# A change to a kernel

A Trainium2 kernel in Tile. Each change is traced through the code before it is run; then its result is given, and at the end why.

## The inputs

From the reference program:

~~~python
D_MODEL = 1024
BATCH = 1
SEQ = 1024
DEPTH = 2
N_EVEN = (DEPTH + 1) // 2
N_ODD = DEPTH // 2
LRU_WIDTH = D_MODEL // 2
LRU_HEADS = 8
LRU_HEAD_DIM = LRU_WIDTH // LRU_HEADS
LRU_CONV = 4
LRU_C = 8.0
LRU_MIN_RAD = 0.9
LRU_MAX_RAD = 0.999
SC_WIDTH = D_MODEL // 2
SC_CONV = 3
EVEN_IN = 2 * LRU_WIDTH + 3 * SC_WIDTH
SGU_WIDTH = D_MODEL // 2
SGU_HEADS = 8
SGU_HEAD_DIM = SGU_WIDTH // SGU_HEADS
CHUNK = 128
FOX_HEADS = 8
FOX_HEAD_DIM = 64
FOX_WIDTH = FOX_HEADS * FOX_HEAD_DIM
Q_BLOCK = 128
ODD_IN = 2 * SGU_WIDTH + 3 * FOX_WIDTH + FOX_HEADS
D_FF = 2816
FFN_CONV = 3
EPS = 1e-6
kernel_name = "hybrid_rglru_shortconv_sgu_fox_block"
_drawn_inputs = setup_inputs
def setup_inputs(seed: int = 0) -> dict:
    key = jax.random.key(seed)
    ks = jax.random.split(key, 32)
    f32 = jnp.float32
    def dense(k, shape, fan_in):
        return jax.random.normal(k, shape, f32) * fan_in ** -0.5
    def gain(k, shape):
        return 1.0 + 0.05 * jax.random.normal(k, shape, f32)
    def bias(k, shape):
        return 0.1 * jax.random.normal(k, shape, f32)
    a_c = jax.random.uniform(ks[9], (N_EVEN, LRU_WIDTH), f32, LRU_MIN_RAD, LRU_MAX_RAD)
    s_base = a_c ** (1.0 / LRU_C)
    lru_lambda = jnp.log(s_base) - jnp.log1p(-s_base)
    return {
        "x": jax.random.normal(ks[0], (BATCH, SEQ, D_MODEL), f32),
        "mix0_norm": gain(ks[1], (N_EVEN, D_MODEL)),
        "mix0_w_in": dense(ks[2], (N_EVEN, D_MODEL, EVEN_IN), D_MODEL),
        "lru_conv_w": dense(ks[3], (N_EVEN, LRU_CONV, LRU_WIDTH), LRU_CONV),
        "lru_conv_b": bias(ks[4], (N_EVEN, LRU_WIDTH)),
        "lru_wa": dense(ks[5], (N_EVEN, LRU_HEADS, LRU_HEAD_DIM, LRU_HEAD_DIM), LRU_HEAD_DIM),
        "lru_ba": bias(ks[6], (N_EVEN, LRU_WIDTH)),
        "lru_wx": dense(ks[7], (N_EVEN, LRU_HEADS, LRU_HEAD_DIM, LRU_HEAD_DIM), LRU_HEAD_DIM),
        "lru_bx": bias(ks[8], (N_EVEN, LRU_WIDTH)),
        "lru_lambda": lru_lambda,
        "sconv_w": dense(ks[10], (N_EVEN, SC_CONV, SC_WIDTH), SC_CONV),
        "sconv_b": bias(ks[11], (N_EVEN, SC_WIDTH)),
        "mix0_w_out": dense(ks[12], (N_EVEN, LRU_WIDTH + SC_WIDTH, D_MODEL), LRU_WIDTH + SC_WIDTH),
        "mix1_norm": gain(ks[13], (N_ODD, D_MODEL)),
        "mix1_w_in": dense(ks[14], (N_ODD, D_MODEL, ODD_IN), D_MODEL),
        "sgu_norm": gain(ks[15], (N_ODD, SGU_WIDTH)),
        "sgu_w": dense(ks[16], (N_ODD, SGU_HEADS, CHUNK, CHUNK), CHUNK),
        "sgu_b": 1.0 + bias(ks[17], (N_ODD, SGU_HEADS, CHUNK)),
        "fox_bf": bias(ks[18], (N_ODD, FOX_HEADS)),
        "mix1_w_out": dense(ks[19], (N_ODD, SGU_WIDTH + FOX_WIDTH, D_MODEL), SGU_WIDTH + FOX_WIDTH),
        "ffn_norm": gain(ks[20], (DEPTH, D_MODEL)),
        "ffn_up": dense(ks[21], (DEPTH, D_MODEL, 2 * D_FF), D_MODEL),
        "ffn_conv_w": dense(ks[22], (DEPTH, FFN_CONV, 2 * D_FF), FFN_CONV),
        "ffn_conv_b": bias(ks[23], (DEPTH, 2 * D_FF)),
        "ffn_down": dense(ks[24], (DEPTH, D_FF, D_MODEL), D_FF),
        "final_norm": gain(ks[25], (D_MODEL,)),
    }
def setup_inputs(seed=0):
    import zlib
    import numpy as np
    out = dict(_drawn_inputs(seed))
    spreads = {}
    factors = {'lru_ba': 6.802, 'lru_bx': 4.326, 'sgu_norm': 5.299, 'fox_bf': 4.769}
    for name, (base, spread) in spreads.items():
        noise = np.random.default_rng([zlib.crc32(name.encode()), seed]).standard_normal(out[name].shape)
        drawn = base * np.exp(spread * noise) if base else spread * noise
        out[name] = __import__('jax').numpy.asarray(drawn.astype(out[name].dtype))
    for name, factor in factors.items():
        out[name] = (out[name] * factor).astype(out[name].dtype)
    return out
~~~

## The kernel

This version passes the check below. Parts that the changes do not touch are left out, as marked.

~~~python
from contextlib import ExitStack, nullcontext
import concourse.bass as bass
import concourse.tile as tile
from concourse import mybir
from concourse.masks import make_identity
from concourse._compat import with_exitstack
F32 = mybir.dt.float32
F32R = mybir.dt.float32r
AF = mybir.ActivationFunctionType
ALU = mybir.AluOpType
AX = mybir.AxisListType
PSUM = bass.MemoryType.PSUM
DRAM = bass.MemoryType.DRAM
P = 128
T = 1024
H = 512
D = 1024
DC = 8
NH = 8
HD = 64
DFF = 2816
NF = DFF // P
EPS = 1e-6
LEAD = 16
TICK = 5
BANKS = {"S": 2, "pf": 3, "pt": 2, "acc": 1}
LAG = 2
EARLY = 3
NTH = 3
NWST = 2
MARKS = [LEAD, 49, 84, 122, 163, 200, 243, 263, 300]
LRU_C = 8.0
GROUPS = {0: [(0, 8), (8, 6), (14, 8)], 1: [(0, 8), (8, 6), (14, 4), (18, 4)]}
HALF = (slice(0, H), slice(H, T))
START = [(a[0], int(a[1])) for a in "r0 r1 s0 r2 s1 p0 r3 s2 p1 s3 p2 w0 p3".split()]
A_STEPS = ((), (0,), (1,), (2,), (3,), (4,), (5,), (6, 7))
def run(*gens):
    for g in gens:
        for _ in g:
            pass
def weave(main, fill, pace, done=0, stop=None):
    for pos in main:
        want = pace(pos)
        while done < want and fill is not None:
            if next(fill, "end") == "end":
                fill = None
            done += 1
        if stop is not None and pos >= stop:
            break
    if fill is not None:
        run(fill)
class Weights:
    def __init__(self, nc, pool, plan):
        self.nc, self.pool, self.plan = nc, pool, plan
        self.eng = nc.vector
        self.more = None
        self.raw, self.ready = [], {}
        self.n_dma = self.n_conv = self.n_get = self.n_take = 0
        self.n_ring = 0
    def _dma(self):
        n = NWST + (self.more is not None)
        while self.n_dma < min(self.n_conv + n, len(self.plan)):
            key, ap = self.plan[self.n_dma]
            k, m = ap.shape[1], ap.shape[2]
            if self.more is not None and self.n_dma % 3 == 2:
                w = self.more.tile([P, DC, P], F32, tag="wst2", name=f"wst{self.n_dma}")
            else:
                w = self.pool.tile([P, DC, P], F32, tag="wst", bufs=NWST, name=f"wst{self.n_dma}")
            self.nc.sync.dma_start(w[:, :k, :m], ap)
            self.raw.append((w, k, m))
            self.n_dma += 1
    def pair(self):
        n = self.n_ring
        self.n_ring += 1
        if self.more is not None and n % 5 > 2:
            return [self.more.tile([P, DC, P], F32R, tag=t, bufs=2, name=f"{t}x{n}")
                    for t in ("wh2", "wl2")]
        return [self.pool.tile([P, DC, P], F32R, tag=t, bufs=3, name=f"{t}{n}")
                for t in ("wh", "wl")]
    def ahead(self, depth=3, eng=None):
        self._dma()
        while self.n_conv < min(self.n_get + depth, len(self.plan)):
# ... lines 83 to 85 left out
            wh, wl = self.pair()
            self.nc.scalar.copy(wh[:, :k, :m], w[:, :k, :m])
            (eng or self.eng).tensor_tensor(
                wl[:, :k, :m], w[:, :k, :m], wh[:, :k, :m].bitcast(F32), op=ALU.subtract)
# ... lines 90 to 93 left out
    def get(self, key, depth=3):
        assert self.plan[self.n_get][0] == key, (self.plan[self.n_get][0], key)
        self.ahead(depth)
        r = self.ready.pop(self.n_get)
        self.n_get += 1
        return r
    def take(self, key):
        assert self.plan[self.n_take][0] == key + "*", (self.plan[self.n_take][0], key)
        self._dma()
        self.n_take += 1
        return self.raw[self.n_take - 1][0]
    def done(self):
        self.n_conv += 1
        self.n_get += 1
        self._dma()
@with_exitstack
def trunk(ctx: ExitStack, tc: tile.TileContext, x, mix0_norm, mix0_w_in, lru_conv_w, lru_conv_b,
# ... lines 111 to 117 left out
    def win(w, c0):
        return w[0, :, c0:c0 + P].rearrange("(k p) m -> p k m", p=P)
# ... lines 120 to 133 left out
        def dn(h, f0, n):
            for oc in range(DC):
                plan.append((f"{ly}d{h}{f0}{oc}",
                             ffn_down[ly, f0 * P:(f0 + n) * P, oc * P:(oc + 1) * P]
                             .rearrange("(k p) m -> p k m", p=P)))
# ... lines 139 to 151 left out
        def p_sgu(c):
            plan.append((f"1g{c}", win(mix1_w_in, 512 + c * P)))
            plan.append((f"1u{c}", win(mix1_w_in, c * P)))
        def p_qkv(c):
            for i, nm in enumerate("qkv"):
                plan.append((f"1{nm}{c}", win(mix1_w_in, 1024 + 512 * i + c * P)))
# ... lines 158 to 167 left out
    cp = ctx.enter_context(tc.tile_pool(name="const", bufs=1))
    wpool = ctx.enter_context(tc.tile_pool(name="wp", bufs=1))
    tmp = ctx.enter_context(tc.tile_pool(name="tmp", bufs=1))
    dram = ctx.enter_context(tc.tile_pool(name="dr", bufs=1, space=DRAM))
    W = Weights(nc, wpool, plan)
    def t4(name):
        return tmp.tile([P, T], F32, tag="t4", bufs=4, name=name)
    def t2(name):
        return tmp.tile([P, H], F32, tag="t2", bufs=4, name=name)
    def pbig(name):
        return psum["big"].tile([P, T], F32, tag="big", name=name)
    psum = {}
    def open_psum(name):
        psum["one"] = None
        psum["cms"] = [tc.tile_pool(name=f"{t}{name}", bufs=n, space=PSUM)
                       for t, n in (("big", 2), ("sml", 4))]
        psum["big"], psum["sml"] = [cm.__enter__() for cm in psum["cms"]]
    def close_psum():
        for cm in psum["cms"][::-1]:
            cm.__exit__(None, None, None)
    open_psum("a")
    def psml(name):
        if psum["one"]:
            return psum["one"](name)
        return psum["sml"].tile([P, H], F32, tag="sml", name=name)
    eps = cp.tile([P, 1], F32, name="eps")
    dve.memset(eps, EPS)
    junk = cp.tile([P, 1], F32, name="junk")
    act.activation(junk, eps, AF.Abs_reciprocal_sqrt)
    ident = cp.tile([P, P], F32, name="ident")
    make_identity(nc, ident)
    ones = cp.tile([P, P], F32, name="ones")
    pool.memset(ones, 1.0 / D)
    def load_rows(name, groups):
        n = sum(r for _, r in groups)
        raw = t2(f"raw_{name}")[:, :P]
        at, offs = 0, []
        for ap, r in groups:
            nc.sync.dma_start(raw[at:at + r, :], ap)
            offs.append(at)
            at += r
        t = cp.tile([P, n], F32, name=f"par_{name}")
        return t, offs, raw, n
    def turn_rows(t, offs, raw, n):
        ps = psml("pt")
        pe.transpose(ps[:, :n], raw[:n, :], ident[:n, :n])
        dve.tensor_copy(t, ps[:, :n])
        return t
    def r1(ap):
        return ap.rearrange("a (c p) -> (a c) p", p=P)
    AH = cp.tile([P, DC, T], F32R, name="AH")
    AL = cp.tile([P, DC, T], F32R, name="AL")
    st = {"hT": None, "pool": None}
    def open_h(name):
        st["pool"] = tc.tile_pool(name=f"h_{name}", bufs=1, side="right")
        p = st["pool"].__enter__()
        st["hT"] = p.tile([P, DC, T], F32, name=f"hT_{name}")
    def close_h():
        st["pool"].__exit__(None, None, None)
        st["hT"] = None
    hdr = dram.tile([P, DC, T], F32, name="hdr")
    class Norm:
        def __init__(self, half, gcol, name, put=False):
            self.h, self.gcol, self.name = half, gcol, f"{name}{half}"
            self.put = put
            self.hT = st["hT"]
            self.ss = None
        def sq(self, c):
            s = HALF[self.h]
            t = self.ss = (t2(f"ss_{self.name}") if c == 0 else self.ss)
            if c == 0:
                act.activation(t, self.hT[:, c, s], AF.Square)
            else:
                q = t2(f"sq_{self.name}{c}")
                act.activation(q, self.hT[:, c, s], AF.Square)
                dve.tensor_tensor(t, t, q, op=ALU.add)
        def rstd(self):
            ps = psml(f"ms_{self.name}")
            pe.matmul(ps, ones, self.ss, start=True, stop=True)
            r0, q = t2(f"r0_{self.name}"), t2(f"q_{self.name}")
            act.activation(r0, ps, AF.Abs_reciprocal_sqrt, bias=eps)
            dve.scalar_tensor_tensor(q, ps, EPS, r0, op0=ALU.add, op1=ALU.mult)
            dve.scalar_tensor_tensor(q, q, -0.5, r0, op0=ALU.mult, op1=ALU.mult)
            dve.scalar_tensor_tensor(r0, q, 1.5, r0, op0=ALU.add, op1=ALU.mult)
            self.r = r0
        def chunk(self, c, eng=None):
            s = HALF[self.h]
            y = self.hT[:, c, s] if self.put else t2(f"y_{self.name}{c}")
            dve.scalar_tensor_tensor(y, self.hT[:, c, s], self.gcol(c), self.r,
                                     op0=ALU.mult, op1=ALU.mult)
            split(AH[:, c, s], AL[:, c, s], y, eng or (pool if c % 2 else dve))
        def rest(self):
            self.rstd()
            for c in range(DC):
                self.chunk(c, dve)
    def rsqrt_set():
        act.activation(junk, eps, AF.Abs_reciprocal_sqrt)
    def split(h, l, src, eng=None):
        return (act.copy(h, src),
                (eng or dve).tensor_tensor(l, src, h.bitcast(F32), op=ALU.subtract))
    def proj_half(ps, w, s, hook=None):
        wh, wl = w
        for k in range(DC):
            for i, (a, b) in enumerate(((wh, AH), (wh, AL), (wl, AH))):
                pe.matmul(ps, a[:, k], b[:, k, s], start=(k == 0 and i == 0),
                          stop=(k == DC - 1 and i == 2))
            if k == 3 and hook is not None:
                hook()
    def proj(key):
        w = W.get(key)
        ps = pbig(key)
        for s in HALF:
            proj_half(ps[:, s], w, s)
        return ps
    def proj_two(k1, k2, hook=None, between=None):
        w1, w2 = W.get(k1), W.get(k2)
        p1, p2 = pbig(k1), pbig(k2)
        for h, s in enumerate(HALF):
            for p_, w in ((p1, w1), (p2, w2)):
                proj_half(p_[:, s], w, s, hook)
                hook = None
            if h == 0 and between is not None:
                between()
        return p1, p2
    def conv(dst, src, taps, bias):
        n = len(taps)
        act.activation(dst, src, AF.Identity, scale=taps[n - 1], bias=bias)
        for j in range(n - 2, -1, -1):
            dl = n - 1 - j
            dve.scalar_tensor_tensor(dst[:, dl:], src[:, :T - dl], taps[j], dst[:, dl:],
                                     op0=ALU.mult, op1=ALU.add)
    def cols(t, off, n=1):
        return lambda c: t[:, off + c:off + c + 1]
    order = [s for s in ("mix0", "ffn0", "mix1", "ffn1") if s in stages] + ["fin"]
    sp_cm = tc.tile_pool(name="start", bufs=1)
    spl = sp_cm.__enter__()
    g0 = spl.tile([P, D], F32, name="g0")
    xs_, last = [], {}
    class Start:
        def __init__(self, half):
            self.h = half
            self.ss = spl.tile([P, 4, 4], F32, name=f"sss{half}")
        def load(self, tt):
            xt = spl.tile([P, D], F32, tag="x", bufs=5, name=f"x{tt}")
            nc.sync.dma_start(xt, x[tt * P:(tt + 1) * P, :])
            xs_.append(xt)
        def root(self, tt):
            y = t4(f"xn{tt}")
            sm = self.ss[:, tt % 4]
            v, r, q = sm[:, 1:2], sm[:, 2:3], sm[:, 3:4]
            act.activation(y, xs_[tt], AF.Square, accum_out=sm[:, 0:1])
            dve.tensor_scalar(v, sm[:, 0:1], 1.0 / D, EPS, op0=ALU.mult, op1=ALU.add)
            act.activation(r, v, AF.Abs_reciprocal_sqrt)
            dve.tensor_tensor(q, v, r, op=ALU.mult)
            dve.scalar_tensor_tensor(q, q, -0.5, r, op0=ALU.mult, op1=ALU.mult)
            dve.scalar_tensor_tensor(r, q, 1.5, r, op0=ALU.add, op1=ALU.mult)
            return y, r
        def scale(self, tt, y, r):
            dve.scalar_tensor_tensor(y, xs_[tt], r, g0, op0=ALU.mult, op1=ALU.mult)
        def put(self, tt, y):
            for q_ in range(2):
                ps = psml(f"xp{tt}{q_}")
                for i in range(4):
                    c = 4 * q_ + i
                    pe.transpose(ps[:, i * P:(i + 1) * P], y[:, c * P:(c + 1) * P], ident)
                src = ps.rearrange("p (i t) -> p i t", i=4)
                dst = slice(4 * q_, 4 * q_ + 4), slice(tt * P, (tt + 1) * P)
                last["act"] = act.copy(AH[:, dst[0], dst[1]], src)
                last["dve"] = dve.tensor_tensor(
                    AL[:, dst[0], dst[1]], src, AH[:, dst[0], dst[1]].bitcast(F32),
                    op=ALU.subtract)
        def rest(self):
            t0 = 4 * self.h
            if self.h == 0:
                warm = psml("warm")
                for _ in range(12):
                    pe.matmul(warm[:, :P], ident, ident, start=True, stop=True)
            ys = {}
            for op, i in START:
                if op == "r":
                    ys[i] = self.root(t0 + i)
                elif op == "s":
                    self.scale(t0 + i, *ys[i])
                elif op == "p":
                    self.put(t0 + i, ys[i][0])
                elif self.h == 0:
                    W.ahead(1, pool)
            if self.h == 1:
                turn_rows(*par_rows)
                sp_cm.__exit__(None, None, None)
    norm = [Start(0), Start(1)]
    for tt in range(4):
        norm[0].load(tt)
        if tt == 0:
            nc.sync.dma_start(g0, mix0_norm.partition_broadcast(P))
    W._dma()
    par_rows = load_rows("a", [
# ... lines 365 to 373 left out
    for tt in range(4, 8):
        norm[0].load(tt)
    norm[0].rest()
    class Out:
        def __init__(self, ly):
            self.ly = ly
            open_h(f"o{ly}")
            self.hT = st["hT"]
            if ly:
                for s in HALF:
                    for c in range(DC):
                        nc.sync.dma_start(self.hT[:, c, s], hdr[:, c, s])
            g = gcols[order[order.index(f"mix{ly}") + 1]]
            self.norms = [Norm(h, g, f"no{ly}", put=True) for h in range(2)]
        def residual(self, oc):
            xc = t4(f"xc{oc}").rearrange("p (n c) -> p n c", n=DC)
            nc.sync.dma_start(xc, x[:, oc * P:(oc + 1) * P].rearrange("(n p) c -> p n c", p=P))
            for h in range(2):
                ps = psml(f"xr{oc}{h}")
                for i in range(4):
                    pe.transpose(ps[:, i * P:(i + 1) * P], xc[:, 4 * h + i], ident)
                act.copy(self.hT[:, oc, HALF[h]], ps)
        def evict(self, ps, h, oc):
            s, hT = HALF[h], self.hT
            if h == 1 and oc == 0:
                self.norms[0].rstd()
            dve.tensor_tensor(hT[:, oc, s], ps, hT[:, oc, s], op=ALU.add)
            nc.sync.dma_start(hdr[:, oc, s], hT[:, oc, s])
            self.norms[h].sq(oc)
            for c in A_STEPS[oc] if h else ():
                self.norms[0].chunk(c)
        def block(self, h, oc):
            ps = psml(f"op{self.ly}{h}{oc}")
            proj_half(ps, W.get(f"{self.ly}o{h}{oc}"), HALF[h])
            return ps
    def out_proj0(y_rest):
# ... lines 410 to 412 left out
        for oc in range(DC):
            w = W.get(f"0o0{oc}")
            if oc < DC - 1:
                o_.residual(oc + 1)
            ps = psml(f"op00{oc}")
            proj_half(ps, w, HALF[0])
            if oc == 0:
# ... lines 420 to 424 left out
        for oc in range(DC):
            o_.evict(o_.block(1, oc), 1, oc)
        return o_.norms
    cw = {}
    def load_cw(ly):
        w = [ffn_conv_w[ly, k].rearrange("(c p) -> c p", p=P) for k in range(3)]
        b = ffn_conv_b[ly].rearrange("(c p) -> c p", p=P)
        rows = (load_rows(f"c{ly}0", [(w[0], 44), (w[1], 44)]),
                load_rows(f"c{ly}1", [(w[2], 44), (b, 44)]))
        def turn():
            cw[ly] = [turn_rows(*r) for r in rows]
        return turn
    hid = [dram.tile([P, NF, T], F32, name=f"hid{i}") for i in range(2)]
    def ffn(ly, norms):
        after = order[order.index(f"ffn{ly}") + 1]
        taps = [cols(cw[ly][0], 0), cols(cw[ly][0], 44), cols(cw[ly][1], 0)]
        bias = cols(cw[ly][1], 44)
        fp = tc.tile_pool(name=f"ffn{ly}", bufs=1)
        pl = fp.__enter__()
        TH = pl.tile([P, 3, 4, H], F32R, name=f"TH{ly}")
        TL = pl.tile([P, 3, 4, H], F32R, name=f"TL{ly}")
        fd_cm = tc.tile_pool(name=f"fd{ly}", bufs=1)
        fd = fd_cm.__enter__()
        A0, A1 = HALF
        Y = {"11": [t[:, 0:4, A0] for t in (AH, AL)], "21": [t[:, 4:8, A0] for t in (AH, AL)],
# ... lines 450 to 454 left out
        def prep_a(f):
            w = ws[f] = {"g": W.take(f"{ly}g{f}"), "v": W.take(f"{ly}v{f}"), "a": W.pair()}
            split(*w["a"], w["g"])
        def prep_s(f, n):
            w = ws[f]
            g, v = w["g"], w["v"]
            if n == 0:
                s1 = w["s1"] = (t2(f"s1{ly}{f}") if w2[0] is None else
                                w2[0].tile([P, H], F32, tag="s1", bufs=2, name=f"s1{ly}{f}")
                                ).rearrange("p (k m) -> p k m", k=4)
                dve.tensor_tensor(s1, v[:, 0:4], v[:, 4:8], op=ALU.add)
                dve.tensor_tensor(v[:, 0:4], g[:, 0:4], v[:, 0:4], op=ALU.subtract)
            else:
                dve.tensor_tensor(g[:, 0:4], w["s1"], g[:, 0:4], op=ALU.subtract)
                dve.tensor_tensor(g[:, 4:8], g[:, 4:8], g[:, 0:4], op=ALU.subtract)
        def prep_b(f):
            w = ws[f]
            w["b"] = W.pair()
            low = split(*w["b"], w["g"])[1]
            W.done()
            return low
        def prep_c(f):
            w = ws[f]
            w["c"] = W.pair()
            split(*w["c"], w["v"])
            W.done()
        def prep_d(f):
            w = ws[f]
            w["d"] = [fd.tile([P, 4, P], F32R, tag=t, name=f"{t}{ly}{f}") for t in ("dh", "dl")]
            split(*w["d"], w["s1"])
        def prod(ps, x, k0, y, first=True):
            (xh, xl), (yh, yl) = x, Y[y]
            for k in range(4):
                for i, (a, b) in enumerate(((xh, yh), (xh, yl), (xl, yh))):
                    last = pe.matmul(ps, a[:, k0 + k], b[:, k],
                                     start=(first and k == 0 and i == 0),
                                     stop=(k == 3 and i == 2), skip_group_check=True)
            return last
        def t4x(name):
            return w2[0].tile([P, T], F32, tag="t4x", bufs=2, name=name)
        class Tail:
            def __init__(self, f, g, v):
                self.f, self.g, self.v = f, g, v
            def ident(self):
                f, new = self.f, t4x if w2[0] is not None else t4
                self.cg, self.cv = new(f"cg{ly}{f}"), new(f"cv{ly}{f}")
                act.activation(self.cg, self.g, AF.Identity, scale=taps[2](f), bias=bias(f))
                act.activation(self.cv, self.v, AF.Identity, scale=taps[2](NF + f),
                               bias=bias(NF + f))
            def tap(self, dst, src, c, j):
                dl = 2 - j
                dve.scalar_tensor_tensor(dst[:, dl:], src[:, :T - dl], taps[j](c), dst[:, dl:],
                                         op0=ALU.mult, op1=ALU.add)
            def conv_g(self):
                for j in (1, 0):
                    self.tap(self.cg, self.g, self.f, j)
            def silu(self):
                act.activation(self.cg, self.cg, AF.Silu)
            def conv_v(self, j):
                self.tap(self.cv, self.v, NF + self.f, j)
            def end(self):
                dve.tensor_tensor(self.cv, self.cv, self.cg, op=ALU.mult)
                nc.sync.dma_start(hid[ly][:, self.f], self.cv)
            def rest(self):
                self.conv_g()
                self.silu()
                self.conv_v(1)
                self.conv_v(0)
                self.end()
            def whole(self):
                self.ident()
                self.rest()
        p0 = proj_two(f"{ly}g0", f"{ly}v0", norms[1].rest)
        prep_a(1)
        prep_s(1, 0)
        prep_s(1, 1)
        y11, y21, y12, y22 = (st["hT"][:, a, s] for s in HALF
                              for a in (slice(0, 4), slice(4, 8)))
        tt2 = [t4(f"T2{i}{ly}").rearrange("p (k t) -> p k t", k=2) for i in range(2)]
        ks = slice(0, 2), slice(2, 4)
        dve.tensor_tensor(y11, y12, y11, op=ALU.subtract)
        for k, t in zip(ks, tt2):
            dve.tensor_tensor(t, y22[:, k], y11[:, k], op=ALU.subtract)
            t2h, t2l = split(TH[:, 0, k], TL[:, 0, k], t)
        prep_b(1)
        first = [t4(f"{n}0{ly}") for n in "gv"]
        act.copy(first[0], p0[0])
        prep_d(1)
        def tokens(p1):
            with tc.issue_after(t2h.ins), tc.issue_after(t2l.ins):
                _, t1l = split(*Y["1"], y11)
                dve.tensor_tensor(y12[:, ks[0]], y22[:, ks[0]], y12[:, ks[0]], op=ALU.subtract)
            with tc.issue_after(p1.ins), tc.issue_after(t1l.ins):
                dve.tensor_tensor(y12[:, ks[1]], y22[:, ks[1]], y12[:, ks[1]], op=ALU.subtract)
                split(TH[:, 1, ks[0]], TL[:, 1, ks[0]], y12[:, ks[0]])
                prep_c(1)
                split(TH[:, 1, ks[1]], TL[:, 1, ks[1]], y12[:, ks[1]])
                act.copy(first[1], p0[1])
                for k, t in zip(ks, tt2):
                    dve.tensor_tensor(y21[:, k], y21[:, k], t, op=ALU.subtract)
                    _, t4l = split(TH[:, 2, k], TL[:, 2, k], y21[:, k])
            close_h()
            w2_cm = tc.tile_pool(name=f"w2{ly}", bufs=1)
            W.more = w2[0] = w2_cm.__enter__()
            return w2_cm, t4l
        prev = Tail(0, *first)
        slots = [(AH[:, c], AL[:, c]) for c in range(DC)]
        th6, tl6 = (t.rearrange("p a b t -> p (a b t)").rearrange("p (s t) -> p s t", t=T)
                    for t in (TH, TL))
        slots += [(th6[:, c], tl6[:, c]) for c in range(6)]
        def stage(f, slot):
            r = t4(f"hr{ly}{f}")
            nc.sync.dma_start(r, hid[ly][:, f])
            split(*slots[slot], r)
        w = ws[1]
        X, R, YZ = psml(f"X{ly}1"), psml(f"R{ly}1"), pbig(f"YZ{ly}1")
        y_, z_ = YZ[:, HALF[0]], YZ[:, HALF[1]]
        g, v = t4(f"g{ly}1"), t4(f"v{ly}1")
        prod(X, w["a"], 0, "11")
        p1 = t2(f"p1{ly}1")
        w2_cm, t4l = tokens(act.copy(p1, X))
        with tc.issue_after(t4l.ins):
            prep_a(2)
        prod(y_, w["a"], 4, "21")
        dve.tensor_tensor(g[:, HALF[0]], y_, p1, op=ALU.add)
        prod(R, w["b"], 4, "22")
        prod(X, w["b"], 0, "2", False)
        u2 = t2(f"u2{ly}1")
        act.copy(u2, X)
        m5 = prod(z_, w["d"], 0, "1")
        prep_s(2, 0)
        with tc.issue_after(m5.ins):
            prod(X, w["c"], 0, "3", False)
        u3 = t2(f"u3{ly}1")
        act.copy(u3, X)
        prep_s(2, 1)
        prep_d(2)
        dve.tensor_tensor(v[:, HALF[1]], z_, u3, op=ALU.add)
        dve.tensor_tensor(u2, z_, u2, op=ALU.add)
        dve.tensor_tensor(g[:, HALF[1]], R, u2, op=ALU.add)
        b2l = prep_b(2)
        p4 = prod(X, w["c"], 4, "4", False)
        act.copy(v[:, HALF[0]], X)
        with tc.issue_after(b2l.ins):
            prep_c(2)
            prev.whole()
        prev = Tail(1, g, v)
        prev.ident()
        for f in range(2, NF):
            w, nxt = ws.pop(f), f + 1 if f + 1 < NF else None
            X = psml(f"X{ly}{f}")
            YZ = pbig(f"YZ{ly}{f}")
            y_, z_ = YZ[:, HALF[0]], YZ[:, HALF[1]]
            g, v = t4(f"g{ly}{f}"), t4(f"v{ly}{f}")
            with tc.issue_after(p4.ins) if f == 2 else nullcontext():
                prod(X, w["a"], 0, "11")
            p1 = t2(f"p1{ly}{f}")
            act.copy(p1, X)
            if nxt:
                prep_a(nxt)
            prev.conv_g()
            prod(y_, w["a"], 4, "21")
            prev.silu()
            dve.tensor_tensor(g[:, HALF[0]], y_, p1, op=ALU.add)
            prev.conv_v(1)
            prod(X, w["b"], 0, "2", False)
            u2 = t2(f"u2{ly}{f}")
            act.copy(u2, X)
            prev.conv_v(0)
            prev.end()
            prod(z_, w["d"], 0, "1")
            p5 = t2(f"p5{ly}{f}")
            act.copy(p5, z_)
            if nxt:
                prep_s(nxt, 0)
            prod(X, w["c"], 0, "3", False)
            u3 = t2(f"u3{ly}{f}")
            act.copy(u3, X)
            if nxt:
                prep_s(nxt, 1)
                prep_d(nxt)
            else:
                for c in range(4):
                    stage(c, c)
            dve.tensor_tensor(v[:, HALF[1]], p5, u3, op=ALU.add)
            prod(z_, w["b"], 4, "22", False)
            dve.tensor_tensor(g[:, HALF[1]], z_, u2, op=ALU.add)
            if nxt:
                prep_b(nxt)
            prod(X, w["c"], 4, "4", False)
            act.copy(v[:, HALF[0]], X)
            if nxt:
                prep_c(nxt)
# ... lines 648 to 650 left out
        for c in range(4, 8):
            stage(c, c)
        prev.rest()
        W.more = w2[0] = None
        w2_cm.__exit__(None, None, None)
        fd_cm.__exit__(None, None, None)
        open_h(f"f{ly}")
# ... lines 658 to 660 left out
        def down(h, tag, f0, a, oc):
            wh, wl = W.get(f"{ly}d{tag}{f0}{oc}")
            for s in (HALF if h is None else (HALF[h],)):
                ps = psml(f"dp{ly}{f0}{oc}{s.start}")
                n = len(a)
                for k in range(n):
                    ah, al = a[k]
                    for i, (p_, q_) in enumerate(((wh, ah), (wh, al), (wl, ah))):
                        pe.matmul(ps, p_[:, k], q_[:, s], start=(k == 0 and i == 0),
                                  stop=(k == n - 1 and i == 2))
                dve.tensor_tensor(hT[:, oc, s], ps, hT[:, oc, s], op=ALU.add)
        def finish(f0, a):
# ... lines 673 to 679 left out
            fin_cm = tc.tile_pool(name="fin", bufs=1)
            pl = fin_cm.__enter__()
            gf = pl.tile([P, D], F32, name="gf")
            nc.sync.dma_start(gf, final_norm.rearrange("(a d) -> a d", a=1).partition_broadcast(P))
            rsqrt_set()
            def residual(tt):
                r = t4(f"res{tt}")
                for q in range(2):
                    ps = psml(f"rt{tt}{q}")
                    for i in range(4):
                        pe.transpose(ps[:, i * P:(i + 1) * P],
                                     hT[:, 4 * q + i, tt * P:(tt + 1) * P], ident)
                    act.copy(r[:, HALF[q]], ps)
                return r
            def part(ps, tt, k0, k1):
                ts_ = slice(tt * P, (tt + 1) * P)
                for s in HALF:
                    for k in range(k0, k1):
                        (ah, al), (wh, wl) = a[k], ws[k]
                        for i, (p_, q_) in enumerate(((ah, wh), (al, wh), (ah, wl))):
                            pe.matmul(ps[:, s], p_[:, ts_], q_[:, s], start=(k == 0 and i == 0),
                                      stop=(k == n - 1 and i == 2), skip_group_check=True)
            def out_tile(tt, ps, r):
                o_ = t4(f"o{tt}")
                sm = pl.tile([P, 4], F32, tag="fsm", bufs=3, name=f"fsm{tt}")
# ... lines 705 to 716 left out
            res = [residual(0), residual(1)]
            ps = [pbig("f0"), pbig("f1")]
            for tt in range(2):
                part(ps[tt], tt, 0, n - 1)
            for tt in range(DC):
                if tt >= 2:
                    ps.append(pbig(f"f{tt}"))
                    part(ps[tt], tt, 0, n - 1)
                part(ps[tt], tt, n - 1, n)
# ... lines 726 to 760 left out
    def mix0(norms):
        pxa, pga = proj_two("0xa0", "0ga0", between=norms[1].rest)
        yp = tc.tile_pool(name="y0", bufs=1)
        ypl = yp.__enter__()
        Y = ypl.tile([P, DC, T], F32, name="Y0")
        lp = tc.tile_pool(name="l0", bufs=1)
        pl = lp.__enter__()
        small = pl.tile([P, 40], F32, name="lsm")
# ... lines 769 to 791 left out
        for nm, wsrc in (("a", lru_wa), ("x", lru_wx)):
# ... lines 793 to 798 left out
            h_ = pl.tile([P, 4, P], F32R, name=f"gwh{nm}")
            l_ = pl.tile([P, 4, P], F32R, name=f"gwl{nm}")
            with tc.issue_after(last["act"].ins), tc.issue_after(last["dve"].ins):
                split(h_, l_, raw)
            gw.append((h_, l_))
        def lt(name, bufs=1, dt=F32):
            return pl.tile([P, T], dt, tag=name[:-1], bufs=bufs, name=name)
        def gate(name, w, c, xh, xl):
            out_ = []
            for hh, s in enumerate(HALF):
                ps = psml(f"{name}{hh}")
                for i, (a, b) in enumerate(((w[0], xh), (w[0], xl), (w[1], xh))):
                    pe.matmul(ps, a[:, c], b[:, s], start=i == 0, stop=i == 2)
                out_.append((ps, s))
            return out_
# ... lines 814 to 817 left out
        def y_put(c, h):
            split(AH[:, c, HALF[h]], AL[:, c, HALF[h]], Y[:, c, HALF[h]])
        for c in range(4):
# ... lines 821 to 831 left out
            cpr = t4(f"cpr{c}")
            act.copy(cpr, pcp)
            pra = gate(f"ra{c}", gw[0], c, xh, xl)
            pix = gate(f"ix{c}", gw[1], c, xh, xl)
# ... lines 836 to 865 left out
        lp.__exit__(None, None, None)
        r = out_proj0(lambda: [y_put(c, 1) for c in range(DC)])
        yp.__exit__(None, None, None)
        return r
    def mix1(norms):
        close_h()
        close_psum()
        ps_cm = tc.tile_pool(name="ps1", bufs=1, space=PSUM)
        psp = ps_cm.__enter__()
        keep_cm, rest_cm = (tc.tile_pool(name=n, bufs=1) for n in ("l1k", "l1r"))
        keep, rest = keep_cm.__enter__(), rest_cm.__enter__()
        lo, hi = slice(0, HD), slice(HD, P)
        def bank(tag, name):
            return psp.tile([P, H], F32, tag=tag, bufs=BANKS[tag], name=name)
        def pfill(name):
            return bank("pf", name)
        def ptask(name):
            return bank("pf", name)
        psum["one"] = pfill
        pend = []
        def after(n, fn):
            pend.append([n, fn])
        def tick():
            due = []
            for t in pend:
                t[0] -= 1
                if t[0] == 0:
                    due.append(t)
            for t in due:
                pend.remove(t)
                t[1]()
# ... lines 897 to 912 left out
        fraw = rest.tile([P, DC, NH], F32, name="fraw")
        pool.dma_start(fraw, mix1_w_in[0, :, 2560:2568].rearrange("(k p) m -> p k m", p=P))
        fst = rest.tile([P, DC, 16], F32R, name="fst")
        split(fst[:, :, 0:8], fst[:, :, 8:16], fraw)
        bf = rest.tile([8, 1], F32, name="bf")
        pool.dma_start(bf, fox_bf.rearrange("a h -> h a"))
        sel = rest.tile([16, 8], F32, name="sel")
        dve.tensor_tensor(sel, ident[0:16, 0:8], ident[0:16, 8:16], op=ALU.add)
        cdr = dram.tile([NH, T], F32, name="cdr")
        ydr = dram.tile([P, DC, T], F32, name="ydr")
# ... lines 923 to 925 left out
        def f_half(hh):
            pf = pfill(f"f{hh}")
            for k in range(DC):
                for i, b in enumerate((AH, AL)):
                    pe.matmul(pf[0:16], fst[:, k], b[:, k, HALF[hh]], start=(k == 0 and i == 0),
                              stop=(k == DC - 1 and i == 1))
            rows = t2(f"frow{hh}")
            act.copy(rows[0:16], pf[0:16])
            f_rows.append(rows)
        def f_end():
            for hh, s in enumerate(HALF):
                pg = bank("acc", f"fl{hh}")
                pe.matmul(pg[0:8], sel, f_rows[hh][0:16], start=True, stop=True)
                dve.tensor_scalar(lx[0:8, s], pg[0:8], bf, None, op0=ALU.add)
            act.activation(cr[0:8], lx[0:8], AF.Abs)
            act.activation(cr[0:8], cr[0:8], AF.Sigmoid)
            act.activation(cr[0:8], cr[0:8], AF.Ln)
            dve.scalar_tensor_tensor(lx[0:8], lx[0:8], 0.0, cr[0:8], op0=ALU.min, op1=ALU.add)
            dve.tensor_tensor_scan(cr[0:8], on8[0:8], lx[0:8], 0.0, op0=ALU.mult, op1=ALU.add)
            nc.sync.dma_start(cdr, cr[0:8])
        stk, cbs = {}, {}
        def load_c(h_):
            cbs[h_] = (keep if h_ % 2 else rest).tile([P, T], F32, tag="cb", name=f"cb{h_}")
            nc.sync.dma_start(cbs[h_], cdr[h_:h_ + 1, :].partition_broadcast(P))
        def qkv(pr, first=False):
            e, o_ = 2 * pr, 2 * pr + 1
            sides = ((e, lo, hi), (o_, hi, lo))
            def stack(tag, h_, shape):
                if (tag, h_) not in stk:
                    p_, n_ = (keep, 1) if h_ % 4 == 3 else (rest, 3 if tag == "qs" else 2)
                    stk[tag, h_] = p_.tile(shape, F32R, tag=tag, bufs=n_, name=f"{tag}{h_}")
                return stk[tag, h_]
            def tail_q(ps, s, hh):
                for h_, r, nr in sides:
                    q = stack("qs", h_, [P, T])
                    act.activation(q[r, s], ps[r], AF.Copy, scale=-(HD ** -0.5))
                    dve.scalar_tensor_tensor(q[nr, s], ps[r], -(HD ** -0.5),
                                             q[r, s].bitcast(F32), op0=ALU.mult, op1=ALU.subtract)
            def tail_k(ps, s, hh):
                for h_, r, nr in sides:
                    k_, l_ = stack("kh", h_, [P, T]), stack("kl", h_, [P, T])
                    act.copy(k_[r, s], ps[r])
                    dve.tensor_tensor(l_[r, s], ps[r], k_[r, s].bitcast(F32), op=ALU.subtract)
                    pool.tensor_copy(k_[nr, s], k_[r, s].bitcast(F32))
                    nc.sync.dma_start(l_[nr, s].bitcast(F32), l_[r, s].bitcast(F32))
            def tail_v(ps, s, hh):
                v = t2(f"v{pr}{hh}")
                act.copy(v, ps)
                def turn():
                    pt = ptask(f"vt{pr}{hh}")
                    for i in range(4):
                        pe.transpose(pt[:, i * P:(i + 1) * P], v[:, i * P:(i + 1) * P], ident)
                    pv = pt.rearrange("p (n c) -> p n c", n=4)
                    for h_, r, _ in sides:
                        vv = stack("vv", h_, [P, DC, P])[:, 4 * hh:4 * hh + 4]
                        act.copy(vv[:, :, lo], pv[:, :, r])
                        dve.tensor_tensor(vv[:, :, hi], pv[:, :, r], vv[:, :, lo].bitcast(F32),
                                          op=ALU.subtract)
                after(1, turn)
            tails = {"q": tail_q, "k": tail_k, "v": tail_v}
            if first:
                ws = {nm: W.get(f"1{nm}{pr}") for nm in "qkv"}
                for nm in "qkv":
                    yield from half(f"1{nm}{pr}", ws[nm], 0, tails[nm],
                                    norms[1].rest if nm == "q" else None)
                for nm in "qkv":
                    yield from half(f"1{nm}{pr}", ws[nm], 1, tails[nm])
# ... lines 993 to 1003 left out
        def attn(h_):
# ... lines 1005 to 1009 left out
            def soft(j):
                n = (j + 1) * P
                q_ = slice(j * P, n)
                S = []
# ... lines 1014 to 1019 left out
                cm = keep.tile([P, P], F32, tag="cm", bufs=2, name=f"cm{h_}{j}")
                pool.affine_select(cm, cb[:, q_], [[-1, P]], ALU.is_ge, 1e30, base=0,
                                   channel_multiplier=1)
                sm = keep.tile([P, 8], F32, tag="sm", bufs=4, name=f"sm{h_}{j}")
# ... lines 1024 to 1037 left out
            def pv(g):
                j0, j1 = pts[2 * g], pts[2 * g + 1]
                acc = []
                def mm(m, th, tl):
                    if not acc:
                        acc.append(bank("acc", f"acc{h_}{g}"))
                    for i in range(2):
                        kb = 2 * m + i
                        c0 = P if kb == 2 * g + 1 else 0
                        for z, t in enumerate((th, tl)):
                            pe.matmul(acc[0][:, c0:256], stk["vv", h_][:, kb],
                                      t[:, 256 * i:256 * i + 256 - c0],
                                      start=(kb == 0 and z == 0),
                                      stop=(kb == 2 * g + 1 and z == 1), skip_group_check=True)
                todo = []
                for m in range(g + 1):
# ... lines 1054 to 1060 left out
                    th = keep.tile([P, H], F32R, tag="th", bufs=NTH, name=f"th{h_}{g}{m}")
                    tl = keep.tile([P, H], F32R, tag="tl", bufs=NTH, name=f"tl{h_}{g}{m}")
                    act.copy(th[:, :a], pt[:, :a])
                    dve.tensor_tensor(tl[:, :a], pt[:, :a], th[:, :a].bitcast(F32),
                                      op=ALU.subtract)
                    todo.append((m, th, tl))
                    if len(todo) == LAG:
                        mm(*todo.pop(0))
                    yield
                while todo:
                    mm(*todo.pop(0))
                    if todo:
                        yield
                yt = keep.tile([P, 256], F32, tag="yt", bufs=2, name=f"yt{h_}{g}")
                act.copy(yt[lo], acc[0][hi, :256])
                if h_ == NH - 1:
                    at = rows, 7, slice(256 * g, 256 * g + 256)
# ... lines 1078 to 1084 left out
        def chain(heads):
            prev = None
            for h_ in heads:
                soft, pv = attn(h_)
                n = 0
                for step in steps(soft, pv, prev, h_):
                    n += 1
                    yield h_ + min(n / 22, 0.999)
                prev = pv
            for _ in prev(3):
                n += 1
                yield h_ + min(n / 22, 0.999)
# ... lines 1097 to 1111 left out
        mhalf = rest.tile([P, 8], F32, name="mhalf")
        pool.memset(mhalf, -0.5)
        def sgu(c):
            raw = t2(f"sw{c}")[:, :256].rearrange("p (e s) -> p e s", e=2)
            nc.sync.dma_start(raw, sgu_w[0, 2 * c:2 * c + 2].rearrange("e t s -> t e s"))
            gain = rest.tile([P, P], F32, tag="gain", name=f"gain{c}")
# ... lines 1118 to 1120 left out
            wth = rest.tile([P, 2, P], F32R, tag="wth", name=f"wth{c}")
            wtl = rest.tile([P, 2, P], F32R, tag="wtl", name=f"wtl{c}")
            us = []
            def turn_w():
                pw = ptask(f"pw{c}")
                for e in range(2):
                    pe.transpose(pw[:, e * P:(e + 1) * P], raw[:, e], ident)
                pw_ = pw[:, :256].rearrange("p (e s) -> p e s", e=2)
                split(wth, wtl, pw_)
            def tail_g(ps, s, hh):
                gz = t2(f"gz{c}{hh}")
                act.activation(gz, ps, AF.Gelu_apprx_tanh)
                after(1, lambda: norm_g(gz, s, hh))
            def norm_g(gz, s, hh):
                pt = ptask(f"gt{c}{hh}")
# ... lines 1136 to 1139 left out
                sm = rest.tile([P, 4, 8], F32, tag="gsm", bufs=2, name=f"gsm{c}{hh}")
# ... lines 1141 to 1152 left out
                gvh = rest.tile([P, H], F32R, tag="gvh", name=f"gvh{c}{hh}")
                gvl = rest.tile([P, H], F32R, tag="gvl", name=f"gvl{c}{hh}")
                split(gvh, gvl, sq)
                after(1, lambda: mix(hh, gvh, gvl, g3))
            def mix(hh, gvh, gvl, sg):
                gh, gl = (t.rearrange("p (n d) -> p n d", n=4) for t in (gvh, gvl))
                pm = ptask(f"pm{c}{hh}").rearrange("p (e n d) -> p e n d", e=2, n=4)
                for e in range(2):
                    d_ = slice(e * HD, (e + 1) * HD)
                    for i, (a, b) in enumerate(((wth, gh), (wth, gl), (wtl, gh))):
                        pe.matmul(pm[:, e], a[:, e], b[:, :, d_], start=i == 0, stop=i == 2)
                    act.activation(sg[:, :, d_], pm[:, e], AF.Identity,
                                   bias=par[:, o_gb + 2 * c + e:o_gb + 2 * c + e + 1])
                after(1, lambda: gate(hh, sg))
            def tail_u(ps, s, hh):
                u = t2(f"u{c}{hh}")
                act.activation(u, ps, AF.Gelu_apprx_tanh)
                us.append(u)
            def gate(hh, sg):
                pt = ptask(f"mt{c}{hh}")
                for i in range(4):
                    pe.transpose(pt[:, i * P:(i + 1) * P], sg[:, i], ident)
                dve.tensor_tensor(us[hh], pt, us[hh], op=ALU.mult)
                if c == 3:
                    split(AH[:, 3, HALF[hh]], AL[:, 3, HALF[hh]], us[hh])
                else:
                    nc.sync.dma_start(ydr[:, c, HALF[hh]], us[hh])
# ... lines 1180 to 1184 left out
        def fill():
            for pr in range(4):
                yield from sgu(pr)
                if pr < 3:
                    yield from qkv(pr + 1)
            while pend:
                tick()
                yield
        run(qkv(0, first=True))
        filler = fill()
        for _ in range(LEAD):
            next(filler)
        heads = chain(range(NH))
        weave(heads, filler,
              lambda pos: MARKS[int(pos)] + (pos % 1) * (MARKS[int(pos) + 1] - MARKS[int(pos)]),
              LEAD, stop=7 + 13 / 22)
        rest_cm.__exit__(None, None, None)
        def y_half(h):
            s = HALF[h]
            for c in (0, 1, 2, 4, 5, 6, 7):
                r = lo if c == 7 else slice(0, P)
                y = t2(f"yr{h}{c}")
                nc.sync.dma_start(y[r], ydr[r, c, s])
                split(AH[r, c, s], AL[r, c, s], y[r])
        y_half(0)
        o_ = Out(1)
        def part(ps, w, ks):
            for k in ks:
                for i, (a, b) in enumerate(((w[0], AH), (w[0], AL), (w[1], AH))):
                    pe.matmul(ps, a[:, k], b[:, k, HALF[0]], start=(k == 0 and i == 0),
                              stop=(k == DC - 1 and i == 2))
                yield
        def blocks():
# ... lines 1218 to 1223 left out
            for oc in range(EARLY):
                ps, w = early.pop(0)
                yield from part(ps, w, (DC - 1,))
                o_.evict(ps, 0, oc)
# ... lines 1228 to 1232 left out
        def share(pos):
            n_[0] += 1
            return 2.4 * n_[0]
# ... lines 1236 to 1241 left out
        for oc in range(DC):
# ... lines 1243 to 1245 left out
            o_.evict(ps, 1, oc)
        return o_.norms
    for s_ in order[:-1]:
        if s_ == "mix0":
# ... lines 1250 to 1256 left out
_INS = ['x', 'mix0_norm', 'mix0_w_in', 'lru_conv_w', 'lru_conv_b', 'lru_wa', 'lru_ba', 'lru_wx',
# ... lines 1258 to 1260 left out
_OUTS = [((1, 1024, 1024), 'float32')]
def kernel(**inputs):
# ... lines 1263 to 1269 left out
    for name in _INS:
        a = _np.ascontiguousarray(inputs[name])
        arrays[f"in_{name}_dram"] = a
        args.append(nc.dram_tensor(f"in_{name}_dram", a.shape, _mybir.dt.from_np(a.dtype), kind="ExternalInput").ap())
    for i, (shape, dtype) in enumerate(_OUTS):
        dt = _mybir.dt.from_np(_np.dtype(dtype))
        args.append(nc.dram_tensor(f"out_{i}_dram", shape, dt, kind="ExternalOutput").ap())
    with _tile.TileContext(nc) as tc:
        trunk(tc, *args)
    r = _run(nc, [arrays], core_ids=[0])
# ... lines 1280 to 1282 left out
~~~

## The check

Each version is built for the chip and then run in the instruction-level simulator with its race detector on. The run must end, and the outputs must be finite and agree with the reference within bounds. A version can fail by a data race, a semaphore race, a deadlock, NaN or inf, wrong values, a read of memory that it has not written, or a refusal by the build. The simulator fills memory that was never written with NaN and refuses most reads of bytes that still belong to an earlier tile. Tile gives a tile its slot at its first write; tiles of one tag take their slots in the order in which the code first writes them, while other ready work may be reordered; a deadlock over slots is found when the kernel is built. The race detector takes semaphore waits and drains, with what follows from them, as order. Queue order serves between TensorE's matmuls and transposes, except in the row-tile case below; on another engine it does not order a compute instruction's write after an earlier compute instruction's read, whatever the distance. It also counts as data races, when nothing orders them, two engines on one PSUM bank and 32-partition quadrant, reads included; two matmuls from different row tiles of one tiling mode into one bank and quadrant; and two Pool instructions in which different Q7 cores both read or both write the same 16 partitions, the cores being counted from each operand's start partition. A wait on an engine's compute instruction covers its earlier compute instructions. Most reads of SBUF or PSUM bytes last written under another tensor's name are refused, padding included.

## Change 1, to the kernel above

~~~diff
--- before.py
+++ after.py
@@ -524,7 +524,7 @@
             def whole(self):
                 self.ident()
                 self.rest()
-        p0 = proj_two(f"{ly}g0", f"{ly}v0", norms[1].rest)
+        p0 = list(proj_two(f"{ly}g0", f"{ly}v0", norms[1].rest))
         prep_a(1)
         prep_s(1, 0)
         prep_s(1, 1)
@@ -538,9 +538,9 @@
             t2h, t2l = split(TH[:, 0, k], TL[:, 0, k], t)
         prep_b(1)
         first = [t4(f"{n}0{ly}") for n in "gv"]
-        act.copy(first[0], p0[0])
+        act.copy(first[0], p0.pop(0))
         prep_d(1)
-        def tokens(p1):
+        def tokens(p1, add_g):
             with tc.issue_after(t2h.ins), tc.issue_after(t2l.ins):
                 _, t1l = split(*Y["1"], y11)
                 dve.tensor_tensor(y12[:, ks[0]], y22[:, ks[0]], y12[:, ks[0]], op=ALU.subtract)
@@ -549,7 +549,9 @@
                 split(TH[:, 1, ks[0]], TL[:, 1, ks[0]], y12[:, ks[0]])
                 prep_c(1)
                 split(TH[:, 1, ks[1]], TL[:, 1, ks[1]], y12[:, ks[1]])
-                act.copy(first[1], p0[1])
+                act.copy(first[1], p0.pop())
+                after_g = add_g()
+            with tc.issue_after(after_g.ins):
                 for k, t in zip(ks, tt2):
                     dve.tensor_tensor(y21[:, k], y21[:, k], t, op=ALU.subtract)
                     _, t4l = split(TH[:, 2, k], TL[:, 2, k], y21[:, k])
@@ -567,16 +569,16 @@
             nc.sync.dma_start(r, hid[ly][:, f])
             split(*slots[slot], r)
         w = ws[1]
-        X, R, YZ = psml(f"X{ly}1"), psml(f"R{ly}1"), pbig(f"YZ{ly}1")
-        y_, z_ = YZ[:, HALF[0]], YZ[:, HALF[1]]
+        X, R = psml(f"X{ly}1"), psml(f"R{ly}1")
+        y_, z_ = pbig(f"Y{ly}1")[:, HALF[0]], pbig(f"Z{ly}1")[:, HALF[1]]
         g, v = t4(f"g{ly}1"), t4(f"v{ly}1")
         prod(X, w["a"], 0, "11")
         p1 = t2(f"p1{ly}1")
-        w2_cm, t4l = tokens(act.copy(p1, X))
+        copied = act.copy(p1, X)
+        prod(y_, w["a"], 4, "21")
+        w2_cm, t4l = tokens(copied, lambda: dve.tensor_tensor(g[:, HALF[0]], y_, p1, op=ALU.add))
         with tc.issue_after(t4l.ins):
             prep_a(2)
-        prod(y_, w["a"], 4, "21")
-        dve.tensor_tensor(g[:, HALF[0]], y_, p1, op=ALU.add)
         prod(R, w["b"], 4, "22")
         prod(X, w["b"], 0, "2", False)
         u2 = t2(f"u2{ly}1")
~~~

### Trace

1. Hunks in order.
- `p0 = list(proj_two(...))`: the tuple of the two `big` PSUM tiles becomes a list.
- `act.copy(first[0], p0.pop(0))`: same operand (the g0 tile), removed from the list. `tokens(p1, add_g)` gains a callable.
- In `tokens`: `p0.pop()` gives the v0 tile; `after_g = add_g()` runs inside the blocks behind `p1` and `t1l`; the `y21` loop leaves those blocks and enters `tc.issue_after(after_g.ins)`.
- `YZ` (one `big` tile) becomes two `big` tiles, Y and Z, with the left half of one and the right half of the other used.
- `prod(y_, w["a"], 4, "21")` moves before `tokens`. The add into `g[:, HALF[0]]`, a `t4` tile, moves inside `tokens`, before the `y21` loop.

2. List and pops. `proj_two` returns `p1, p2`. The list has two entries; `pop(0)` returns g0 and leaves [v0]; `pop()` returns v0. `tokens` is called once per `ffn`, so the list is never popped empty. The operands match the old `p0[0]` and `p0[1]`.

3. PSUM capacity. `open_psum` gives `big` 2 slots of [128, 1024] fp32, 4 KiB or two banks each, and `sml` 4 slots of one bank: 4 + 4 = 8 banks. No tag or pool is added, so the total is unchanged.

4. Can Y and Z get `big` slots? First writes under the tag run g0, v0, Y1, Z1, YZ2.
- Y1 is first written by `prod(y_, w["a"], 4, "21")` and needs g0's slot. g0's last reader is `act.copy(first[0], p0.pop(0))`, which precedes it in the code and does not depend on Y1.
- Z1 is first written by `prod(z_, w["d"], 0, "1")` after `tokens`. It needs v0's slot, whose last reader is `act.copy(first[1], p0.pop())` inside `tokens`.
- YZ2 needs Y1's slot, whose last reader is the add into `g[:, HALF[0]]`. That last link depends on the add being able to run; step 7 takes it up.

5. PSUM halves and banks. `y_` is columns 0..511 of Y and `z_` columns 512..1023 of Z, each exactly one 2 KiB bank. The first matmul on each carries `start`: `prod` with `first=True`, k = 0, i = 0. The reads of `y_` and `z_` stay in the written half. The unused halves have no printed reader, so no unwritten PSUM is read here.

6. Does the earlier product 21 read the right data? `Y["21"]` is `AH`/`AL[:, 4:8, A0]`, the split of the norm. In `tokens`, `y21` is a slice of `hT`, and its results go to `TH`/`TL[:, 2]`, not to `AH`/`AL[:, 4:8, A0]`. `w["a"]` was filled by `prep_a(1)`. Where `Y["1"]` lies is among the left-out lines, so nothing is concluded from it. On the weight ring, the reader of pair a1 only moves earlier, which frees its slot no later.

7. The moved add: which slot does `g` get, and when? `t4` is `tmp.tile(..., tag="t4", bufs=4)`. The `t4` tiles around this point, in first-write order:
- `T20` and `T21`, written by `dve.tensor_tensor(t, y22[:, k], y11[:, k], op=ALU.subtract)`;
- `first[0]` (`g0`), written by `act.copy(first[0], ...)`;
- `first[1]` (`v0`), written by `act.copy(first[1], ...)` in `tokens`;
- `g1`, whose first write is now the add in `add_g()`;
- `v1`, first written later by the add into `v[:, HALF[1]]`.
Four tiles fill the four slots before `g1`, so `g1` needs one of them released.

8. Who releases one of the four?
- `T20`: read by the split into `TH[:, 0, 0:2]`, then by `dve.tensor_tensor(y21[:, k], y21[:, k], t, op=ALU.subtract)` at k = 0:2. That is its last access.
- `T21`: the same, at k = 2:4.
- `g0` and `v0`: held by `prev = Tail(0, *first)`. They are read in `ident`, `conv_g` and `conv_v` through `prev.whole()`, which stands after `prep_c(2)` under `issue_after(b2l.ins)`. `b2l` is a DVE instruction from `prep_b(2)`, later than everything in `tokens`.
The earliest possible release is therefore `T20`, by the first `y21` subtraction.

9. Can that subtraction run before the add? It now stands under `with tc.issue_after(after_g.ins):`. The block adds an edge to `after_g` from each instruction traced on `after_g`'s engine. `after_g` is the returned `dve.tensor_tensor` into `g`, and the subtraction is also `dve.tensor_tensor`. So the subtraction is queued behind the add on the same engine.
The loop reads: add waits for a `t4` slot; slot waits for `T20`'s release; release waits for the subtraction at k = 0:2; subtraction waits for the add. `T21` gives the same cycle through k = 2:4.

10. Can another order open the cycle? Could `g1` take its slot before `v0` takes one? Tiles of one tag are first written in code order, and `act.copy(first[1], p0.pop())` is traced before `add_g()`. Even with reordering, `g0` and `v0` stay live until `prev.whole()`. `Tail(0).ident` cannot help: its `t4x` outputs live in the `w2` pool, and the chain leading to it goes through `prep_a(2)`, held behind `t4l`, which is inside the same loop. Before the change the add was traced after `tokens`, so the subtraction ran first, `T20` was released, and `g1` took that slot. The edge and the move together remove that path.

11. Remaining places, briefly. `prep_a(2)` stays under `t4l`, which now comes from the guarded loop, so it inherits the cycle. The add's operands are legal: VectorE with one PSUM tensor input, `y_`, and SBUF `p1`, both written by the two products and the ACT copy beforehand. The ACT copies in the `y21` loop no longer carry edges to `p1`, but their data dependences on the subtraction and on `TH`/`TL` remain tracked.

12. Weighing. The PSUM split, the list and the earlier product all close. The `t4` tag does not: four slots hold `T20`, `T21`, `g0` and `v0`; the fifth tile is wanted by the add, and the only early release stands behind that same add by an explicit edge. This holds on every schedule and would be met while slots are assigned at build, before any value is computed. The forecast is a deadlock over the `t4` slots.

Verdict before the run: it deadlocks (chance of passing: 3 in 100).

### Result

The version deadlocked.

~~~text
DeadlockException: Deadlock detected!
Tile g01_2646 (needed by I-2689, InstTensorTensor from kernel.py::579) is waiting for a slot of tag 't4' of pool 'tmp' (bufs=4); all of that tag's slots are held by T200_2620, T210_2621, g00_2635, v00_2636.
Tile wst42_2700 (needed by I-2701, InstDMACopy from kernel.py::69) is waiting for a slot of tag 'wst' of pool 'wp' (bufs=2); all of that tag's slots are held by wst40_2633, wst41_2684.
Tile YZ02_2811 (needed by I-2834, InstMatmult from kernel.py::489) is waiting for a slot of tag 'big' of pool 'biga' (bufs=2); all of that tag's slots are held by Y01_2644, Z01_2645.
If the tiles on a line above must be live at the same time, raise bufs= for their tag or give some of them another tag.
  line 1279, in kernel: with _tile.TileContext(nc) as tc:
~~~

## Trying a fix

Steps 8 and 9 found this cycle: g01 is step 7's `g1`, blocked by T200, T210, g00 and v00. The waits on wst42 and YZ02 are likely its followers. One `y21` subtraction must precede the add; the first suffices to release T200.

~~~diff
--- before.py
+++ after.py
@@ -551,9 +551,10 @@
                 split(TH[:, 1, ks[1]], TL[:, 1, ks[1]], y12[:, ks[1]])
                 act.copy(first[1], p0.pop())
+                dve.tensor_tensor(y21[:, ks[0]], y21[:, ks[0]], tt2[0], op=ALU.subtract)
                 after_g = add_g()
             with tc.issue_after(after_g.ins):
-                for k, t in zip(ks, tt2):
-                    dve.tensor_tensor(y21[:, k], y21[:, k], t, op=ALU.subtract)
-                    _, t4l = split(TH[:, 2, k], TL[:, 2, k], y21[:, k])
+                split(TH[:, 2, ks[0]], TL[:, 2, ks[0]], y21[:, ks[0]])
+                dve.tensor_tensor(y21[:, ks[1]], y21[:, ks[1]], tt2[1], op=ALU.subtract)
+                _, t4l = split(TH[:, 2, ks[1]], TL[:, 2, ks[1]], y21[:, ks[1]])
             close_h()
             w2_cm = tc.tile_pool(name=f"w2{ly}", bufs=1)
~~~

The first subtraction no longer waits for the add, so T200's slot passes to g01; the second then frees T210's slot for v1. Arithmetic and tile counts stay unchanged, and the add still precedes the second subtraction and both low splits. Y01 and Z01 follow the two projection tiles, and YZ02 can take Y01's slot after the add. The remaining risk is a later wait that the first deadlock hid, perhaps around left-out lines. Chance of passing: 88 in 100.

The patched version passed the check.

The run confirms that one released slot suffices; the patched version was not run on a chip. It cures the fault. It gives up the add's place ahead of the first `y21` subtraction and keeps the earlier product, the `big` split and the edge for the rest. The cause's "must precede the add" is too strong: another tag for `g`, or a larger `bufs=` for `t4`, would also break the cycle if SBUF has room.

## Why change 1 failed

The rule is that a tile gets its slot at its first write, so an instruction that makes this write may not be ordered ahead of every last access that could free the slot. It comes from the stated slot rule and the code, with `bufs=4` in `t4`. Before the change, the add stood after `tokens` and no edge bound the subtractions to it.

On a chip. The build stops while the instructions are being ordered, so no program exists and nothing reaches a chip.

The trace in hindsight. The forecast of the trace was right. Step 9 decided it, with the count of steps 7 and 8, and these steps hold.

One reason in step 10 does not hold: no printed dependence leads from `prep_a(2)` to `Tail(0).ident`, which runs on ACT, while `issue_after(b2l.ins)` binds only DVE instructions. What keeps `g0` and `v0` live are the DVE taps of `conv_g` and `conv_v`, so the conclusion of step 10 stands.

The message also settles the link that step 4 left open: YZ02 waits with Y01 and Z01 holding both `big` slots. Step 6 left the place of `Y["1"]` to left-out lines and concluded nothing from it. The patched version passed with the earlier product and with `YZ` split into two `big` tiles; neither was run alone.

To carry over. When a change orders instructions behind the first write of a pool tile, by an `issue_after` edge or otherwise, count the live tiles of that tag. If they fill its slots, check that at least one of them can make its last access without waiting, directly or through other instructions, for that first write.
